# A change to a kernel

A Trainium2 kernel in raw Bass for eight cores. Each change is traced through the code before it is run; then its result is given, and at the end why.

## The inputs

From the reference program:

~~~python
D_MODEL = 1024
BATCH = 4
SEQ = 4096
DEPTH = 4
DEC_BATCH = 8
DEC_SEQ = 32
PAST_LEN = 2048
CHUNK = 64
N_MIXERS = 4
EXPAND = 2
D_INNER = EXPAND * D_MODEL
MLP_BLOCK = 128
MLP_GROUPS = 8
MLP_GROUP_W = D_INNER // MLP_GROUPS
SCONV_W = 3
CCONV_W = 31
POOL_WINDOWS = (2, 4, 8, 16)
POOL_GROUPS = len(POOL_WINDOWS)
POOL_GROUP_W = D_INNER // POOL_GROUPS
POOL_HIST = max(POOL_WINDOWS) - 1
EPS = 1e-6
kernel_name = "hybrid_streaming_encoder_step"
def setup_inputs(seed: int = 0) -> dict:
    key = jax.random.key(seed)
    ks = jax.random.split(key, 32)
    f32 = jnp.float32
    D, E = D_MODEL, D_INNER
    def nrm(k, shape, scale=1.0):
        return jax.random.normal(k, shape, f32) * scale
    return {
        "x_prompt": nrm(ks[0], (BATCH, SEQ, D)),
        "x_sample": nrm(ks[1], (DEC_BATCH, DEC_SEQ, D)),
        "state_conv_b": nrm(ks[2], (DEC_BATCH, SCONV_W - 1, E)),
        "state_conv_c": nrm(ks[3], (DEC_BATCH, CCONV_W - 1, E), 0.5),
        "state_pool_d": nrm(ks[4], (DEC_BATCH, POOL_HIST, E)),
        "c_prompt": nrm(ks[5], (BATCH, D)),
        "c_sample": nrm(ks[6], (DEC_BATCH, D)),
        "w_ada": nrm(ks[7], (DEPTH, D, 3 * D), 0.5 * D ** -0.5),
        "b_ada": nrm(ks[8], (DEPTH, 3 * D), 0.02),
        "g_norm": 1.0 + nrm(ks[9], (DEPTH, D), 0.02),
        "w_in_a": nrm(ks[10], (D, 3 * E), D ** -0.5),
        "ln_a_g": 1.0 + nrm(ks[11], (E,), 0.02),
        "ln_a_b": nrm(ks[12], (E,), 0.02),
        "w_s_a": nrm(ks[13], (MLP_GROUPS, MLP_BLOCK, MLP_BLOCK), MLP_BLOCK ** -0.5),
        "b_s_a": 1.0 + nrm(ks[14], (MLP_GROUPS, MLP_BLOCK), 0.02),
        "w_out_a": nrm(ks[15], (E, D), E ** -0.5),
        "w_in_b": nrm(ks[16], (D, 4 * E), D ** -0.5),
        "w_conv_b": nrm(ks[17], (SCONV_W, E), SCONV_W ** -0.5),
        "w_out_b": nrm(ks[18], (E, D), E ** -0.5),
        "w_in_c": nrm(ks[19], (D, 3 * E), D ** -0.5),
        "w_conv_c": nrm(ks[20], (CCONV_W, E), CCONV_W ** -0.5),
        "b_conv_c": nrm(ks[21], (E,), 0.02),
        "ln_c_g": 1.0 + nrm(ks[22], (E,), 0.02),
        "ln_c_b": nrm(ks[23], (E,), 0.02),
        "w_out_c": nrm(ks[24], (E, D), E ** -0.5),
        "w_in_d": nrm(ks[25], (D, 2 * E), D ** -0.5),
        "w_pool_d": nrm(ks[26], (POOL_GROUPS, POOL_GROUP_W, POOL_GROUP_W), POOL_GROUP_W ** -0.5),
        "scale_pool_d": 1.0 + nrm(ks[27], (E,), 0.1),
        "w_out_d": nrm(ks[28], (E, D), E ** -0.5),
        "g_final": 1.0 + nrm(ks[29], (D,), 0.02),
    }
~~~

## The kernel

This version passes the check below. Parts that the changes do not touch are left out, as marked.

~~~python
import numpy as np
import concourse.bass as bass
import concourse.mybir as mybir
from concourse.bass_utils import run_bass_kernel_spmd
F32 = mybir.dt.float32
BF16 = mybir.dt.bfloat16
ALU = mybir.AluOpType
AF = mybir.ActivationFunctionType
AX = mybir.AxisListType.X
XY = mybir.AxisListType.XY
D = 1024
E = 2048
EPS = 1e-6
HALO = 50
XTRA = 128 - HALO
NPA = 1024
NCOL = (HALO + NPA, NPA + 32)
LATE = 30
HOFF = (XTRA, 0)
XCOL = (XTRA + NCOL[0], NCOL[1])
HEAD_K = 4
NSLOT = 8
GW = 1120
HIST = {1: 2, 2: 30, 3: 15}
# ... lines 25 to 31 stand in the diff
_o = 0
for _n, _w in CST:
    CST_OFF[_n] = (_o, _w)
    _o += _w
CST_W = _o
CST_HEAD = 16 + 32 + 96
def span(g, late):
    o = LATE if g == 0 and late else 0
    return HOFF[g] + o, NCOL[g] - o
def v3(v, a):
    return v.rearrange("p (a b) -> p a b", a=a)
def eorder(l):
    return [e for e in range(16) if e not in LAST[l]] + list(LAST[l])
class Signal:
    def __init__(self, nc, name, known):
        self.sem = nc.alloc_semaphore(name)
        self.n = 0
        self.at = {}
        self.known = known.get(name, {})
    def tick(self, *key, by=1):
        self.n += by
        self.at[key] = self.n
        return by
    def __getitem__(self, key):
        return self.known.get(key if isinstance(key, tuple) else (key,), 1)
class Pair:
# ... lines 58 to 63 left out
    def take(self, key):
        self.turn ^= 1
        self.slot[key] = self.turn
        before = self.held.get(self.turn)
        self.held[self.turn] = key
        return self.turn, before
    def of(self, key):
        return self.known["slot"].get(key, 0)
    def emptied(self, key, signals):
        name, value = self.known["out"].get(key, ("act", 1))
# ... lines 74 to 76 left out
        self.sem = [nc.alloc_semaphore("ring_%d" % i) for i in range(NSLOT)]
# ... lines 78 to 88 left out
        free, place, count, after, k = list(range(NSLOT)), {}, [0] * NSLOT, {}, 0
# ... lines 90 to 112 left out
def build_program(known):
    nc = bass.Bass("TRN2", target_bir_lowering=False)
    def din(name, shape):
        return nc.dram_tensor(name, list(shape), F32, kind="ExternalInput").ap()
    def dout(name, shape):
        return nc.dram_tensor(name, list(shape), F32, kind="ExternalOutput").ap()
# ... lines 119 to 134 left out
    yp = dout("yp", [8, 128, 2048])
# ... lines 136 to 147 left out
    ps = Pair(known["psum"])
    ring = Ring(nc, known["ring"])
    dma_sem = {}
    def landing(name):
        if name not in dma_sem:
            dma_sem[name] = nc.alloc_semaphore("in_" + name)
        return dma_sem[name]
# ... lines 155 to 168 left out
    gfT = cv("gf")
# ... lines 170 to 173 left out
    xt = [v3(sb("xa_sb", 8 * XCOL[0]), 8), v3(sb("xb_sb", 8 * XCOL[1]), 8)]
    hT = v3(sb("hT", 4 * XCOL[0], BF16), 8)
    ysT = v3(sb("ysT", 8 * NCOL[0], BF16), 16)
# ... lines 177 to 180 left out
    onesD = sb("onesD", 16, BF16)
    onesE = sb("onesE", 16, BF16)
    sel = sb("sel", 128)
# ... lines 184 to 189 left out
    stat = sb("stat", 36)
# ... lines 191 to 198 left out
    def tf(lo, n):
        assert lo + n <= TMPW
        return tmp[:, lo:lo + n]
    def tb(lo, n):
        assert 2 * lo + n <= 2 * TMPW
        return tmpb[:, 2 * lo:2 * lo + n]
    PS = nc.alloc_psum_tensor("ps", [128, 4096], F32)[:, :]
    PSB = v3(PS, 8)
# ... lines 207 to 210 left out
    def ring_ap(spec):
        i = ring.slot(spec)
        return ringT[:, i * 2048:(i + 1) * 2048]
    def whole(g, sl, late=False):
        return PSB[:, 3 * sl:3 * sl + 3, 0:span(g, late)[1] // 3]
    def pieces(g, sl, late=False):
        W = span(g, late)[1] // 3
# ... lines 218 to 228 left out
    def norm_span(g, l):
        c0 = 0 if (l == 0 and g == 0) else span(g, l > 2)[0]
        n = XCOL[g] - c0
        return c0, n, n // 3
# ... lines 233 to 235 left out
    SCR = {0: 2560, 1: 6528, 3: 8000}
# ... lines 237 to 239 left out
    biasL, biasR, biasRS = tb(LB, 512), tb(RBB, 2048), tb(RBS, 512)
    vn = tb(VN, 2048)
    wr = v3(tb(WR, 1024), 8)
    gbc = tf(GBC, 2048)
    outb = outP[2].rearrange("p a b -> p (a b)").bitcast(BF16)
    gvs, vns, wrs = wrep.bitcast(F32), outb[:, 0:512], v3(outb[:, 512:576], 2)
    w32s = v3(histG.rearrange("p a b -> p (a b)").bitcast(F32)[:, 0:64], 2)
    SO = 24
    fx = stat[:, 0:16]
# ... lines 249 to 255 left out
    def zt0(g, c):
        t = [0, 576, 1152, 1728] if g == 0 else [1056, 528, 0]
        return tb(t[c % len(t)], NCOL[g]), len(t)
# ... lines 259 to 264 left out
    def geo2(g):
        NI = NCOL[g]
# ... lines 267 to 279 left out
    def conv_taps(ci):
        return tb(WD[ci], 1024)
    FOLDS = ((3, 2), (1, 0))
    def fold_specs(q):
        return [("pool", q), ("wT", 2 * q), ("wT", 2 * q + 1)], [("fold", 2 * q), ("fold", 2 * q + 1)]
# ... lines 285 to 295 stand in the diff
            ring.ask(spec)
            h.wait_ge(ring.sem[ring.slot(spec)], ring.landed(spec))
            return ring_ap(spec)
        def slot(key):
            sl, before = ps.take(key)
# ... lines 301 to 310 left out
        def in_pairs(g, w, ci, late):
            ho, n = span(g, late)
            return [(w[:, kc, ci * 128:(ci + 1) * 128], hT[:, kc, ho:ho + n]) for kc in range(8)], n // 3
# ... lines 314 to 317 left out
        def inproj_pair(l, keys, g, ws, late=False):
            sls, before = zip(*[ps.take(k) for k in keys])
            for lo, hi in ((0, HEAD_K), (HEAD_K, 8)):
                for j in range(2):
                    if lo == 0 and before[j] is not None:
                        h.wait_ge(*ps.emptied(before[j], signals))
                    pr, W = in_pairs(g, v3(weights(ws[j][0]), 8) if lo == 0 else v3(ring_ap(ws[j][0]), 8), ws[j][1], late)
                    for kc in range(lo, hi):
                        if j == 0:
                            h.wait_ge(dve.sem, dve["h", g, l, kc])
                        ins = steps(sls[j], W, pr[kc:kc + 1], kc == 0, kc == 7)
                    ins.then_inc(pe.sem, pe.tick(*keys[j], *(() if hi == 8 else ("head",))))
        def norm_sums(g, l, d):
            c0, n, W = norm_span(g, l)
            h.wait_ge(act.sem, act["sq", g, l, d])
            for q in range(3):
                ins = h.matmul(PSB[32 * q:32 * q + 32, 6, 0:W], lhsT=onesD, rhs=hT[:, d, c0 + q * W:c0 + (q + 1) * W],
                               start=(d == 0), stop=(d == 7), skip_group_check=True)
            ins.then_inc(pe.sem, pe.tick("nsum", g, l, d))
        def norm_bc(g, l):
            W = norm_span(g, l)[2]
            sl = slot(("nbc", g, l))
            h.wait_ge(act.sem, act["root", g, l])
            for q in range(3):
                ins = h.matmul(PSB[:, 3 * sl + q, 0:W], lhsT=sel[32 * q:32 * q + 32, :], rhs=tf(QD, W)[32 * q:32 * q + 32, :],
                               start=True, stop=True)
            ins.then_inc(pe.sem, pe.tick("nbc", g, l))
        def ada_mm(l, part):
            specs = [("ada%d" % l, part * 4 + q) for q in range(4)]
            ws = [v3(weights(sp), 8) for sp in specs]
            for kc in range(8):
                for q in range(4):
                    ins = h.matmul(PSB[32 * q:32 * q + 32, 6, 0:256], lhsT=sc32[:, kc, :], rhs=ws[q][:, kc, :],
                                   start=(kc == 0), stop=(kc == 7), skip_group_check=True)
# ... lines 352 to 354 left out
        def ada_tr(l, part, scr, before):
            at = tf(scr, 256)
            if before:
                h.wait_ge(dve.sem, dve[("mod",) + before])
            h.wait_ge(act.sem, act["ada", l, part])
            for b in range(2):
                ins = h.transpose(out=PSB[:, 7, b * 128:(b + 1) * 128], in_=at[:, b * 128:(b + 1) * 128], identity=ident)
            ins.then_inc(pe.sem, pe.tick("adat", l, part))
        def ada_hook(l, g, i):
            tab = ADA.get((l, g), {})
            if i in tab:
                ada_mm(*tab[i])
            if i - 1 in tab:
                ada_tr(*tab[i - 1], SCR[l], tab.get(i - 3))
        def keep_warm(k):
            for _ in range(k):
                ins = h.matmul(PSB[:, 5, 0:256], lhsT=sc32f[:, 0:128], rhs=sc32f, start=True, stop=True)
            ins.then_inc(pe.sem, pe.tick("warm", k))
        def mix_sums():
            h.wait_ge(landing("wsm"), 16)
            h.matmul(PSB[:, 2, 0:256], lhsT=sel[0:32, :], rhs=W32[0:32, :, 0:32], start=True, stop=True).then_inc(pe.sem, pe.tick("mixs"))
            h.wait_ge(dve.sem, dve["wmask"])
            for hf in range(2):
                ins = h.matmul(PSB[:, hf, :], lhsT=sel, rhs=W32[:, hf * 4:(hf + 1) * 4, :], start=True, stop=True)
            ins.then_inc(pe.sem, pe.tick("mixsum"))
        def phase0(g):
# ... lines 381 to 390 left out
            vspec = [("in0", 8 + i, g) for i in range(8)]
            for sp in vspec:
# ... lines 393 to 396 left out
            def front(bi, nqs):
                hc = blocks[bi][0]
                b0 = first_bank if bi == 0 else 0
                for nq in nqs:
                    if bi == 0 and b0 + nq < 6:
                        h.wait_ge(*ps.emptied(ps.held[(b0 + nq) // 3], signals))
                    elif bi == 1 and first_bank == 4:
# ... lines 404 to 410 stand in the diff
                        for kk in range(4):
                            ins = h.matmul(PSB[0:128, b0 + nq, :], lhsT=hT[:, kh * 4 + kk, hc:hc + 128], rhs=w[:, kk, :],
                                           start=(kh == 0 and kk == 0), stop=(kh == 1 and kk == 3))
                        ins.then_inc(pe.sem, pe.tick("v", g, bi, nq, kh))
                        if bi == nb - 1:
                            ring.drop(vspec[nq * 2 + kh], pe.n)
# ... lines 417 to 423 left out
            def back(bi):
                _, _, no, w0 = blocks[bi]
                if bi == 0:
                    h.wait_ge(dve.sem, dve["bias"] if g == 0 else dve["mod", 1, 1])
                    if first_bank == 4:
                        h.wait_ge(act.sem, act["vg", g, 0, 1])
# ... lines 430 to 436 left out
                for bk_ in range(4):
# ... lines 438 to 440 left out
                        h.wait_ge(act.sem, act["wr", g, bi])
                    pv = v3(PSB[:, 4 + bk_, :], 4)
                    for i in range(4):
                        cc = bk_ * 4 + i
                        ins = h.matmul(pv[:, i, 0:no], lhsT=vn[0:128, cc * 128:(cc + 1) * 128], rhs=wr[0:128, cc // 2, w0:w0 + no],
# ... lines 446 to 455 stand in the diff
                h.wait_ge(dve.sem, dve["mix", 1, 2, 3])
                h.wait_ge(act.sem, act["ssq"])
                h.matmul(PSB[:, 7, 0:2], lhsT=qsum, rhs=stat[:, SO:SO + 2], start=True, stop=True).then_inc(pe.sem, pe.tick("sst"))
            def sample_back():
                h.wait_ge(dve.sem, dve["mix", 1, 3, 3])
# ... lines 461 to 483 left out
            h.wait_ge(act.sem, act["vg", g, nb - 1, 1])
# ... lines 485 to 539 left out
        def phase2(g):
            NI, NC, CO, HC, WC, RW = geo2(g)
            W = NC // 3
# ... lines 543 to 638 left out
        def pooled_rows(p):
            specs = [("in3", 4 * p + q) for q in range(4)]
            ws = [v3(weights(sp), 8) for sp in specs]
# ... lines 642 to 649 left out
        def out_phase(l, g):
            W = span(g, l > 1)[1] // 3
# ... lines 652 to 656 left out
            ws = [v3(ring_ap(specs[d]), 16) for d in range(2)]
            for sp in specs[:2]:
                ring.ask(sp)
            for lo, hi in zip(CUTS[l], CUTS[l][1:]):
                for d in range(2):
# ... lines 662 to 664 left out
                    for i in range(lo, hi):
# ... lines 666 to 668 left out
                        ins = steps(first[d], W, [(ws[d][:, e, :], ysT[:, e, 0:nc_])], i == 0, i == 15)
# ... lines 670 to 672 left out
            for d in range(8):
                if d >= 2:
                    w = v3(weights(specs[d]), 16)
                    sl = slot(("o", l, g, d))
                    steps(sl, W, [(w[:, e, :], ysT[:, e, 0:nc_]) for e in order]).then_inc(pe.sem, pe.tick("o", l, g, d))
# ... lines 678 to 683 left out
        def last_out():
            order = eorder(3)
            holder = {}
            ws = [v3(ring_ap(("out3", d, 1)), 16) for d in range(8)]
            for d in range(8):
                ring.ask(("out3", d, 1))
            def unit(q, d, lo=0, hi=16):
                u = 8 * q + d
                if u not in bank:
                    if u % 3 == 0:
                        sl, before = ps.take(("l", u))
                        bank[u] = 3 * sl
                        if u < 6:
                            h.wait_ge(*ps.emptied(before, signals))
                    else:
                        bank[u] = bank[u - 1] + 1
                    if bank[u] in holder:
                        h.wait_ge(*holder[bank[u]])
                    holder[bank[u]] = (dve.sem, dve["res", u])
                if q == 0 and lo == 0:
                    weights(("out3", d, 1))
                for i in range(lo, hi):
# ... lines 706 to 732 stand in the diff
                    for k in range(8):
                        norm_sums(0, 4, k)
                if u == 8:
                    norm_bc(0, 4)
                    for i in range(3):
                        holder[3 * ps.turn + i] = (act.sem, act["bc", 0, 4])
            notes["bank"] = bank
# ... lines 740 to 744 left out
        ada_tr(0, 1, SCR[0], None)
        keep_warm(28)
        ada_mm(0, 0)
        ada_tr(0, 0, SCR[0], (0, 1))
# ... lines 749 to 756 left out
    def scalar(h):
        def warm(fn, key):
            h.activation(out=stat[:, 22:23], in_=neghalf, func=fn).then_inc(act.sem, act.tick("warm", key))
        def square(g, l, d):
            c0, n, _ = norm_span(g, l)
            h.activation(out=hT[:, d, c0:c0 + n], in_=xt[g][:, d, c0:c0 + n], func=AF.Square).then_inc(act.sem, act.tick("sq", g, l, d))
        def root(g, l):
            q96 = tf(QD, norm_span(g, l)[2])[0:96, :]
            h.wait_ge(dve.sem, dve["rec", g, l])
            h.activation(out=q96, in_=q96, func=AF.Sqrt).then_inc(act.sem, act.tick("root", g, l))
        def bc_out(g, l):
# ... lines 768 to 770 left out
            h.activation(out=v3(tf(RB, n), 3), in_=PSB[:, 3 * sl:3 * sl + 3, 0:W], func=AF.Copy).then_inc(act.sem, act.tick("bc", g, l))
# ... lines 772 to 775 left out
        def ada_hook(l, g, i):
            tab = ADA.get((l, g), {})
            if i in tab:
                ada_out(*tab[i], SCR[l])
        def phase0(g):
            for c in range(16):
                sl = ps.of(("u", g, c))
                h.wait_ge(pe.sem, pe["u", g, c])
                h.activation(out=v3(ysT[:, c, 0:NCOL[g]], 3), in_=whole(g, sl), func=AF.Gelu).then_inc(act.sem, act.tick("u", g, c))
# ... lines 785 to 788 left out
            first_bank = known["first_bank"].get(g, 0)
            def front(bi):
                so = (bi % 2) * 10
                b0 = first_bank if bi == 0 else 0
                for hf in range(2):
# ... lines 794 to 801 left out
                    h.activation(out=gv, in_=PS[:, b0 * 512 + hf * 1024:b0 * 512 + (hf + 1) * 1024], func=AF.Gelu,
                                 accum_out=stat[:, so + hf:so + hf + 1]).then_inc(act.sem, act.tick("vg", g, bi, hf))
# ... lines 804 to 806 left out
                    h.activation(out=tb(JK, 1024), in_=gv, func=AF.Square,
                                 accum_out=stat[:, so + 2 + hf * 6:so + 3 + hf * 6]).then_inc(act.sem, act.tick("vsq", g, bi, hf))
                    if bi == nb - 1 and hf == 0:
                        scale_w(bi - 1)
            def scale_w(bi):
                h.wait_ge(pool.sem, pool["rs", g, bi])
                if bi:
                    h.wait_ge(pe.sem, pe["mix", g, bi - 1, 3])
# ... lines 815 to 821 stand in the diff
                h.wait_ge(landing("wss"), 64)
                h.wait_ge(pool.sem, pool["rsS"])
                h.activation(out=wrs, in_=w32s, func=AF.Copy, scale=stat[:, SO + 6:SO + 7]).then_inc(act.sem, act.tick("wrs"))
            for bi in range(nb):
                if g == 1 and bi == 4:
# ... lines 827 to 848 left out
        def phase1(g):
            NC = NCOL[g]
            for c in range(16):
# ... lines 852 to 860 left out
                h.activation(out=v3(ysT[:, c, 0:NC], 3), in_=whole(g, sl), func=AF.Silu).then_inc(act.sem, act.tick("z1", g, c))
# ... lines 862 to 864 left out
        def phase2(g):
            NI, NC, CO, HC, WC, RW = geo2(g)
            W = NC // 3
# ... lines 868 to 874 left out
            def square2(c):
# ... lines 876 to 879 left out
                h.activation(out=tb(SQ, NC), in_=ysT[:, c, 0:NC], func=AF.Square).then_inc(act.sem, act.tick("sq2", g, c))
# ... lines 881 to 893 left out
            def z_out(c):
# ... lines 895 to 898 left out
                h.activation(out=v3(tb(ZS[c % 6], NC), 3), in_=whole(g, sl, True), func=AF.Silu).then_inc(act.sem, act.tick("z2", g, c))
# ... lines 900 to 939 left out
            h.activation(out=tf(FV, W)[0:96, :], in_=tf(FV, W)[0:96, :], func=AF.Sqrt).then_inc(act.sem, act.tick("root2", g))
# ... lines 941 to 953 left out
        def phase3(g):
            NC = span(g, True)[1]
            wd = H3 + (NC if g == 0 else NC + H3)
            for j, c in enumerate(CORDER3):
# ... lines 958 to 962 left out
                if g == 1:
                    h.activation(out=pv[:, 0:H3], in_=outP[3][:, c, :], func=AF.Copy).then_inc(act.sem, act.tick("hist", c))
                    h.activation(out=pv[:, H3 + NPA:2 * H3 + NPA], in_=stT[:, c, HS[3]:HS[3] + H3], func=AF.Copy).then_inc(act.sem, act.tick("hist", c, 1))
# ... lines 966 to 972 left out
                h.activation(out=v3(ysT[:, c, 0:NC], 3), in_=whole(g, sl, True), func=AF.Silu).then_inc(act.sem, act.tick("ys3z", g, c))
# ... lines 974 to 980 left out
        def out_phase(l, g):
# ... lines 982 to 990 left out
            warm((AF.Gelu, AF.Silu, AF.Sigmoid, AF.Silu)[ln], (gn, ln))
        def last_out():
            for d in range(8):
                square(0, 4, d)
            for u in range(28):
                if u < 24:
                    q, d = divmod(u, 8)
# ... lines 998 to 1016 stand in the diff
        for d in range(8):
            h.wait_ge(landing("x0%d" % d), 16)
            square(0, 0, d)
        root(0, 0)
        h.wait_ge(pe.sem, pe["mixsum"])
# ... lines 1022 to 1024 left out
        ada_out(0, 1, SCR[0])
        ada_out(0, 0, SCR[0])
        warm(AF.Gelu, "start")
# ... lines 1028 to 1034 left out
    def vector(h):
        def rec(g, l):
            W = norm_span(g, l)[2]
            q96 = tf(QD, W)[0:96, :]
            h.wait_ge(pe.sem, pe["nsum", g, l, 7])
            h.tensor_scalar_add(out=q96, in0=PSB[0:96, 6, 0:W], scalar1=EPS).then_inc(dve.sem, dve.tick("var", g, l))
            h.wait_ge(dve.sem, dve.n)
            h.reciprocal(out=q96, in_=q96).then_inc(dve.sem, dve.tick("rec", g, l))
        def scale(g, l, d):
            c0, n, _ = norm_span(g, l)
            h.tensor_tensor(out=hT[:, d, c0:c0 + n], in0=xt[g][:, d, c0:c0 + n], in1=tf(RB, n), op=ALU.mult).then_inc(dve.sem, dve.tick("hs", g, l, d))
        def modulate(g, l, d):
            c0, n, _ = norm_span(g, l)
            mv, gs = modv(l), gsv(l)
            h.wait_ge(dve.sem, dve["hs", g, l, d])
            for a, b, sq_ in [(c0, c0 + n, 0)] if g == 0 else [(0, NPA, 0), (NPA, NPA + 32, 1)]:
                h.tensor_scalar(out=hT[:, d, a:b], in0=hT[:, d, a:b], scalar1=gs[:, d, sq_:sq_ + 1], scalar2=mv[:, d, sq_:sq_ + 1],
                                op0=ALU.mult, op1=ALU.add).then_inc(dve.sem, dve.tick("h", g, l, d))
        def ada_add(l, part):
# ... lines 1054 to 1056 left out
            for sq_ in range(2):
                h.tensor_tensor(out=mv[:, 8 * part:8 * part + 8, sq_].rearrange("p (q b) -> p q b", q=4), in0=src[:, :, :, sq_],
                                in1=badaT[:, 8 * part:8 * part + 8, l].rearrange("p (q b) -> p q b", q=4), op=ALU.add).then_inc(dve.sem, dve.tick("mod", l, part))
                if part == 1:
                    h.wait_ge(dve.sem, dve.n)
                    h.scalar_tensor_tensor(out=gsv(l)[:, :, sq_], in0=mv[:, 8:16, sq_], scalar=1.0, in1=gnT[:, :, l],
                                           op0=ALU.add, op1=ALU.mult).then_inc(dve.sem, dve.tick("gs", l))
        def ada_hook(l, g, i):
            tab = ADA.get((l, g), {})
            if i - 1 in tab:
                ada_add(*tab[i - 1])
        def mix_bias():
# ... lines 1069 to 1085 left out
            def rows(out, mh, ml, n, first, key):
# ... lines 1087 to 1089 left out
                else:
                    h.scalar_tensor_tensor(out=out, in0=hi[:, 0:n], scalar=mc(mh), in1=out, op0=ALU.mult, op1=ALU.add).then_inc(dve.sem, dve.tick("row", key, mh))
                h.wait_ge(dve.sem, dve.n)
                h.scalar_tensor_tensor(out=out, in0=lo[:, 0:n], scalar=mc(ml), in1=out, op0=ALU.mult, op1=ALU.add).then_inc(dve.sem, dve.tick("row", key, ml))
# ... lines 1094 to 1101 left out
            for i in range(4):
# ... lines 1103 to 1105 left out
                else:
                    h.scalar_tensor_tensor(out=oL, in0=big4[:, :, i, :], scalar=mc(8 + i), in1=oL, op0=ALU.mult, op1=ALU.add).then_inc(
# ... lines 1108 to 1125 left out
        def phase0(g):
# ... lines 1127 to 1132 left out
            def row_stats(bi):
# ... lines 1134 to 1136 left out
                h.tensor_scalar(out=st(3), in0=st(0), scalar1=st(1), scalar2=1.0 / E, op0=ALU.add, op1=ALU.mult).then_inc(dve.sem, dve.tick("st3", g, bi))
                h.tensor_scalar(out=st(8), in0=st(8), scalar1=st(2), scalar2=None, op0=ALU.add).then_inc(dve.sem, dve.tick("st8", g, bi))
                h.wait_ge(dve.sem, dve["st3", g, bi])
                h.tensor_scalar(out=st(4), in0=st(3), scalar1=st(3), scalar2=-EPS, op0=ALU.mult, op1=ALU.add).then_inc(dve.sem, dve.tick("st4", g, bi))
                h.wait_ge(dve.sem, dve.n)
                h.scalar_tensor_tensor(out=st(5), in0=st(8), scalar=1.0 / E, in1=st(4), op0=ALU.mult, op1=ALU.subtract).then_inc(dve.sem, dve.tick("st5", g, bi))
# ... lines 1143 to 1250 left out
        def phase2(g):
            NI, NC, CO, HC, WC, RW = geo2(g)
            W = NC // 3
# ... lines 1254 to 1314 left out
            def variance():
# ... lines 1316 to 1318 left out
                h.tensor_tensor(out=v, in0=m, in1=m, op=ALU.mult).then_inc(dve.sem, dve.tick("m2", g))
                h.wait_ge(dve.sem, dve.n)
                h.scalar_tensor_tensor(out=v, in0=PSB[0:96, 7, 0:W], scalar=1.0, in1=v, op0=ALU.mult, op1=ALU.subtract).then_inc(dve.sem, dve.tick("v1", g))
                h.wait_ge(dve.sem, dve.n)
                h.tensor_scalar(out=v, in0=v, scalar1=0.0, scalar2=EPS, op0=ALU.max, op1=ALU.add).then_inc(dve.sem, dve.tick("v2", g))
                h.wait_ge(dve.sem, dve.n)
                h.reciprocal(out=v, in_=v).then_inc(dve.sem, dve.tick("var", g))
            def center(c):
# ... lines 1327 to 1330 left out
                h.tensor_tensor(out=tf(TT[c % 3], NC), in0=ysT[:, c, 0:NC], in1=tf(MEAN, NC), op=ALU.subtract).then_inc(dve.sem, dve.tick("ctr", g, c))
            def normalise(c):
# ... lines 1333 to 1336 left out
                h.tensor_tensor(out=t, in0=t, in1=tf(RST, NC), op=ALU.mult).then_inc(dve.sem, dve.tick("n2", g, c))
            def product(c):
                y = ysT[:, c, 0:NC]
                h.wait_ge(act.sem, act["n2", g, c])
                h.tensor_tensor(out=y, in0=y, in1=tb(ZS[c % 6], NC), op=ALU.mult).then_inc(dve.sem, dve.tick("ys", 2, g, c))
# ... lines 1342 to 1365 left out
        def phase3(g):
# ... lines 1367 to 1369 left out
            if g == 1:
                h.wait_ge(dve.sem, dve["h", 1, 3, 7])
                for o in (0, 15):
                    h.tensor_copy(out=sc32[:, :, o:o + 15], in_=hT[:, :, NPA - 15 + 32 * (o // 15):NPA + 32 * (o // 15)]).then_inc(
# ... lines 1374 to 1376 left out
            for j, c in enumerate(CORDER3):
# ... lines 1378 to 1387 left out
                if win == 2:
                    h.tensor_tensor(out=cur, in0=pv, in1=pad[:, PD - 1:PD - 1 + wd], op=ALU.add).then_inc(dve.sem, dve.tick("sum", g, j))
                else:
                    h.tensor_tensor_scan(out=cur, data0=pv, data1=pad[:, PD - win:PD - win + wd], initial=0.0, op0=ALU.add, op1=ALU.subtract).then_inc(
                        dve.sem, dve.tick("sum", g, j))
                dl = tf(DL[j % 2], NC)
                h.wait_ge(dve.sem, dve.n)
                for a, n, sh in ([(0, NC, 0)] if g == 0 else [(0, NPA, 0), (NPA, 32, H3)]):
                    h.scalar_tensor_tensor(out=dl[:, a:a + n], in0=cur[:, H3 + a + sh:H3 + a + sh + n], scalar=1.0 / win,
                                           in1=pv[:, H3 + a + sh:H3 + a + sh + n], op0=ALU.mult, op1=ALU.subtract).then_inc(dve.sem, dve.tick("dl", g, j))
                if g == 0:
                    h.tensor_tensor(out=fx, in0=cur[:, H3 + HL:H3 + HL + 16], in1=invc[:, gq * 16:(gq + 1) * 16], op=ALU.mult).then_inc(dve.sem, dve.tick("fx", j))
# ... lines 1400 to 1405 left out
                h.scalar_tensor_tensor(out=ysT[:, c, 0:NC], in0=dl, scalar=prmT[:, c, 6:7], in1=ysT[:, c, 0:NC], op0=ALU.mult, op1=ALU.mult).then_inc(
                    dve.sem, dve.tick("ys", 3, g, c))
        def out_phase(l, g):
            gate = modv(l)
            xo, nc_ = span(g, l > 1)
            W = nc_ // 3
# ... lines 1412 to 1415 left out
            for d in range(8):
                x = xt[g]
# ... lines 1418 to 1420 left out
                h.scalar_tensor_tensor(out=xv, in0=PSB[:, 3 * sl:3 * sl + 3, 0:W], scalar=gate[:, 16 + d, 0:1], in1=xv,
                                       op0=ALU.mult, op1=ALU.add).then_inc(dve.sem, dve.tick("x", l, g, d))
                if g == 1:
                    xs = x[:, d, NPA:NPA + 32]
                    h.wait_ge(dve.sem, dve.n)
                    h.scalar_tensor_tensor(out=xs, in0=PSB[:, 3 * sl + 2, W - 32:W], scalar=gdiff[:, d:d + 1], in1=xs,
                                           op0=ALU.mult, op1=ALU.add).then_inc(dve.sem, dve.tick("x", l, g, d))
# ... lines 1428 to 1430 left out
                for i in plan.get(d, ()):
                    if i == 0:
                        h.wait_ge(act.sem, act["bc", gn, ln])
                    scale(gn, ln, i)
                    modulate(gn, ln, i)
        def last_out():
            gate = modv(3)
            x = xt[1]
            h.tensor_reduce(out=mk_l, in_=v3(ident, 4), axis=AX, op=ALU.add).then_inc(dve.sem, dve.tick("mk_l"))
# ... lines 1440 to 1465 stand in the diff
                if d == 0:
                    h.wait_ge(act.sem, act["bc", 0, 4])
                xs = xt[0][:, d, c0:c0 + n]
# ... lines 1469 to 1478 stand in the diff
                        rec(0, 4)
                    for i in {8: (0,), 11: (1, 2), 14: (3, 4), 17: (5, 6), 20: (7,)}.get(u, ()):
                        apply_a(i)
                else:
                    if u == 26:
                        rstd(2)
            for d in range(8):
                apply(2, d)
        h.memset(onesD, 1.0 / D).then_inc(dve.sem, dve.tick("onesD"))
        h.memset(onesE, 1.0 / E).then_inc(dve.sem, dve.tick("onesE"))
        h.memset(sel, 1.0 / 32).then_inc(dve.sem, dve.tick("sel"))
# ... lines 1490 to 1501 left out
        h.wait_ge(act.sem, act["bc", 0, 0])
# ... lines 1503 to 1516 left out
    def gpsimd(h):
# ... lines 1518 to 1528 left out
        def ada_hook(l, g, i):
            tab = ADA.get((l, g), {})
            if i in tab:
                refill_ada(*tab[i])
        def phase0(g):
# ... lines 1534 to 1537 left out
            def rsqrt(bi):
                so = (bi % 2) * 10
                h.wait_ge(dve.sem, dve["st5", g, bi])
                h.tensor_tensor(out=stat[:, so + 6:so + 7], in0=stat[:, so + 5:so + 6], in1=neghalf, op=ALU.pow).then_inc(pool.sem, pool.tick("rs", g, bi))
            for bi in range(nb):
                if g == 1 and bi == 4:
                    h.wait_ge(dve.sem, dve["s5"])
                    h.tensor_tensor(out=stat[:, SO + 6:SO + 7], in0=stat[:, SO + 5:SO + 6], in1=neghalf, op=ALU.pow).then_inc(pool.sem, pool.tick("rsS"))
# ... lines 1546 to 1575 left out
        def phase2(g):
# ... lines 1577 to 1580 left out
            for i in range(16):
# ... lines 1582 to 1591 left out
                for n in range(6, 16):
                    r, j = divmod(n, 8)
                    src = G[16 * j:16 * j + 16, r * GW // 2 + CO // 2:r * GW // 2 + CO // 2 + RW]
                    h.dma_start(out=R[64 * r:64 * r + 64, j, 0:RW], in_=bass.AP(src.tensor, src.offset, [list(src.ap[0]), [1, 4], [1, RW]])).then_inc(
# ... lines 1596 to 1631 left out
    def sync(h):
        def phase0(g):
            if g == 0:
# ... lines 1635 to 1642 left out
                for d in range(8):
                    h.dma_start(out=xt[1][:, d, :], in_=x_in[1][d]).then_inc(landing("x1%d" % d), 16)
                for q in range(4):
                    h.dma_start(out=w32s[32 * q:32 * q + 32, :, :], in_=ws_d.rearrange("p (a i) -> p a i", a=8)[0:32, 2 * q:2 * q + 2, 0:32]).then_inc(landing("wss"), 16)
            else:
# ... lines 1648 to 1652 left out
                for q in range(4):
                    h.dma_start(out=vrows[:, 512 * q:512 * q + 512], in_=gvs[32 * q:32 * q + 32, :]).then_inc(landing("vrows"), 16)
# ... lines 1655 to 1659 left out
        def phase2(g):
            NI, NC, CO, HC, WC, RW = geo2(g)
            def spread(i):
                ci = i % 2
                R = v3(tb(RBUF[ci], 4480), 8)
                G = tb(GB[ci], GW)
# ... lines 1666 to 1668 left out
                for j in range(6):
                    src = G[16 * j:16 * j + 16, CO // 2:CO // 2 + RW]
                    h.dma_start(out=R[0:64, j, 0:RW], in_=bass.AP(src.tensor, src.offset, [list(src.ap[0]), [1, 4], [1, RW]])).then_inc(
                        landing("shift_sp%d" % ci), 16)
            def gather(c):
                ci = c % 2
                Y = v3(tb(YB[ci], 2 * HC), 2)
                h.wait_ge(act.sem, act["cv", g, c])
                for hf in range(2):
                    h.dma_start(out=v3(ysT[64 * hf:64 * hf + 64, c, 0:NC], 2), in_=Y[:, hf, :]).then_inc(landing("back%d" % ci), 16)
# ... lines 1679 to 1685 left out
            for hf in range(2):
                h.wait_ge(dve.sem, dve["fold", qa, 3, hf])
                h.dma_start(out=w_dram["wpv"][2 * qa + hf], in_=ring_ap(("fold", 2 * qa + hf))).then_inc(landing("folded%d" % hf), 16)
            for hf in range(2):
                h.wait_ge(act.sem, act["fold", qb, 3, hf])
# ... lines 1691 to 1708 stand in the diff
        for d in range(8):
            h.dma_start(out=xt[0][:, d, :], in_=x_in[0][d]).then_inc(landing("x0%d" % d), 16)
        h.dma_start(out=W32.rearrange("p a b -> p (a b)"), in_=ws_d).then_inc(landing("wsm"), 16)
        phase0(0)
        phase0(1)
# ... lines 1714 to 1723 left out
        h.wait_ge(landing("y_act"), 32)
# ... lines 1725 to 1734 left out
def kernel(**inp):
# ... lines 1736 to 1772 left out
    for i in range(8):
# ... lines 1774 to 1779 left out
        tab = np.zeros((4, 16), np.float32)
# ... lines 1781 to 1809 left out
~~~

## The check

Each version is built for the chip and then run in the instruction-level simulator with its race detector on. The run must end, and the outputs must be finite and agree with the reference within bounds. A version can fail by a data race, a semaphore race, a deadlock, NaN or inf, wrong values, a read of memory that it has not written, or a refusal by the build. The simulator fills memory that was never written with NaN and refuses most reads of bytes that still belong to an earlier tile. The race detector takes semaphore waits and drains, with what follows from them, as order. Queue order serves between TensorE's matmuls and transposes, except in the row-tile case below; on another engine it does not order a compute instruction's write after an earlier compute instruction's read, whatever the distance. It also counts as data races, when nothing orders them, two engines on one PSUM bank and 32-partition quadrant, reads included; two matmuls from different row tiles of one tiling mode into one bank and quadrant; and two Pool instructions in which different Q7 cores both read or both write the same 16 partitions, the cores being counted from each operand's start partition. A wait on an engine's compute instruction covers its earlier compute instructions. Most reads of SBUF or PSUM bytes last written under another tensor's name are refused, padding included.

## Change 1, to the kernel above

~~~diff
--- before.py
+++ after.py
@@ -25,7 +25,7 @@
 HS = {1: 0, 2: 2, 3: 32}
 CUTS = {0: (0, 10, 16), 1: (0, 10, 16), 2: (0, 8, 11, 13, 16), 3: (0, 10, 16)}
 LAST = {0: (12, 13, 14, 15), 1: (12, 13, 14, 15), 2: (12, 13, 14, 15), 3: (0, 1, 2, 3)}
-ADA = {(0, 0): {12: (0, 2)}, (0, 1): {1: (1, 0), 3: (1, 1)}, (1, 0): {1: (1, 2), 3: (2, 2), 5: (2, 0)},
+ADA = {(0, 0): {12: (0, 2)}, (0, 1): {1: (1, 0), 5: (1, 1)}, (1, 0): {1: (1, 2), 3: (2, 2), 5: (2, 0)},
        (1, 1): {1: (2, 1), 3: (3, 0), 5: (3, 1)}, (3, 0): {3: (3, 2)}}
 CST = [("c", 16), ("gn", 32), ("bada", 96), ("gf", 8), ("maskc", 1), ("invc", 64), ("prm", 128), ("st", 16 * 47)]
 CST_OFF = {}
@@ -285,11 +285,14 @@
     PV, SM, DL, PD, H3 = (0, 1152, 2304), (3456, 4608), (5760, 6848), 16, 15
     CORDER3 = [c for gq in (3, 2, 1, 0) for c in range(4 * gq, 4 * gq + 4)]
     pooled = tf(8512, 512)
-    WL = NCOL[1] // 3
-    QL = WL // 4
-    sd_l, bd_l, mk_l = tf(1600, QL), tf(1728, WL), tf(2112, 4)
-    def sq_l(d):
-        return tb(2176 + 192 * d, WL)
+    LCOL = ((0, 448), (448, 400), (848, 208))
+    mk_l = tf(1536, 4)
+    def sd_l(q):
+        return tf(1600, LCOL[q][1] // 4)
+    def bd_l(q):
+        return tf(1728, LCOL[q][1])
+    def sq_l(q, d):
+        return tb(2176 + 224 * d, LCOL[q][1])
     def tensor(h):
         bank = {}
         def weights(spec):
@@ -404,7 +407,7 @@
                         h.wait_ge(*ps.emptied(ps.held[nq // 3], signals))
                     elif bi:
                         h.wait_ge(act.sem, act["vg", g, bi - 1, nq // 2])
-                    if g == 1 and bi == 3 and nq == 2:
+                    if g == 1 and bi == 3 and nq == 1:
                         h.wait_ge(act.sem, act["sg"])
                     for kh in range(2):
                         w = v3(weights(vspec[nq * 2 + kh]) if bi == 0 else ring_ap(vspec[nq * 2 + kh]), 4)
@@ -446,10 +449,10 @@
                                        start=False, stop=True, skip_group_check=True)
                     ins.then_inc(pe.sem, pe.tick("mix", g, bi, bk_))
             def sample_front():
-                h.wait_ge(act.sem, act["vg", 1, 2, 1])
+                h.wait_ge(act.sem, act["vg", 1, 2, 0])
                 for kc in range(8):
                     for nq in range(4):
-                        ins = h.matmul(PSB[32 * nq:32 * nq + 32, 2, :], lhsT=hT[:, kc, NPA:NPA + 32], rhs=v3(ring_ap(vspec[nq * 2 + kc // 4]), 4)[:, kc % 4, :],
+                        ins = h.matmul(PSB[32 * nq:32 * nq + 32, 1, :], lhsT=hT[:, kc, NPA:NPA + 32], rhs=v3(ring_ap(vspec[nq * 2 + kc // 4]), 4)[:, kc % 4, :],
                                        start=(kc == 0), stop=(kc == 7), skip_group_check=True)
                 ins.then_inc(pe.sem, pe.tick("sv"))
             def sample_stats():
@@ -706,27 +709,28 @@
                     e = order[i]
                     if u == 0:
                         h.wait_ge(dve.sem, dve["ys", 3, 1, e])
-                    ins = h.matmul(PSB[:, bank[u], 0:WL], lhsT=ws[d][:, e, :], rhs=ysT[:, e, q * WL:(q + 1) * WL], start=(i == 0), stop=(i == 15))
+                    ins = h.matmul(PSB[:, bank[u], 0:LCOL[q][1]], lhsT=ws[d][:, e, :], rhs=ysT[:, e, LCOL[q][0]:sum(LCOL[q])], start=(i == 0), stop=(i == 15))
                 ins.then_inc(pe.sem, pe.tick("l", u, *(() if hi == 16 else ("head",))))
             def sums(q, d):
                 h.wait_ge(act.sem, act["lsq", q, d])
                 if q and d == 0:
                     h.wait_ge(dve.sem, dve["lvar", q - 1])
+                QL = LCOL[q][1] // 4
                 for r in range(4):
-                    ins = h.matmul(PSB[32 * r:32 * r + 32, 7, 0:QL], lhsT=onesD, rhs=sq_l(d)[:, r * QL:(r + 1) * QL],
+                    ins = h.matmul(PSB[32 * r:32 * r + 32, 7, 0:QL], lhsT=onesD, rhs=sq_l(q, d)[:, r * QL:(r + 1) * QL],
                                    start=(d == 0), stop=(d == 7), skip_group_check=True)
                 ins.then_inc(pe.sem, pe.tick("lsum", q, d))
             def bc(q):
                 h.wait_ge(act.sem, act["lroot", q])
                 h.wait_ge(dve.sem, dve["lapp", q - 1, 7] if q else dve["var", 0, 4])
-                h.matmul(PSB[:, 6, 0:WL], lhsT=sel, rhs=bd_l, start=True, stop=True).then_inc(pe.sem, pe.tick("lbc", q))
+                h.matmul(PSB[:, 6, 0:LCOL[q][1]], lhsT=sel, rhs=bd_l(q), start=True, stop=True).then_inc(pe.sem, pe.tick("lbc", q))
             for d in range(6):
                 unit(0, d, 0, 12)
             for u in range(28):
                 if u < 24:
                     unit(u // 8, u % 8, 12 if u < 6 else 0)
-                if u >= 11 and (u - 11) % 8 == 0:
-                    bc((u - 11) // 8)
+                if u in (11, 20, 27):
+                    bc((11, 20, 27).index(u))
                 if u >= 3 and u - 3 < 24:
                     sums((u - 3) // 8, (u - 3) % 8)
                 if u == 5:
@@ -815,7 +819,7 @@
                 h.activation(out=wr, in_=W32, func=AF.Copy, scale=stat[:, (bi % 2) * 10 + 6:(bi % 2) * 10 + 7]).then_inc(act.sem, act.tick("wr", g, bi))
             def sample_front():
                 h.wait_ge(pe.sem, pe["sv"])
-                h.activation(out=gvs, in_=PSB[:, 2, :], func=AF.Gelu, accum_out=stat[:, SO:SO + 1]).then_inc(act.sem, act.tick("sg"))
+                h.activation(out=gvs, in_=PSB[:, 1, :], func=AF.Gelu, accum_out=stat[:, SO:SO + 1]).then_inc(act.sem, act.tick("sg"))
                 h.wait_ge(act.sem, act.n)
                 h.activation(out=tb(JK, 512), in_=gvs, func=AF.Square, accum_out=stat[:, SO + 1:SO + 2]).then_inc(act.sem, act.tick("ssq"))
             def sample_scale():
@@ -998,19 +1002,19 @@
                     if q:
                         h.wait_ge(pe.sem, pe["lsum", q - 1, d])
                     h.wait_ge(dve.sem, dve["res", u])
-                    h.activation(out=sq_l(d), in_=xt[1][:, d, q * WL:(q + 1) * WL], func=AF.Square).then_inc(act.sem, act.tick("lsq", q, d))
+                    h.activation(out=sq_l(q, d), in_=xt[1][:, d, LCOL[q][0]:sum(LCOL[q])], func=AF.Square).then_inc(act.sem, act.tick("lsq", q, d))
                 if u >= 10 and (u - 10) % 8 == 0:
                     q = (u - 10) // 8
                     h.wait_ge(dve.sem, dve["lspread", q])
-                    h.activation(out=bd_l, in_=bd_l, func=AF.Sqrt).then_inc(act.sem, act.tick("lroot", q))
+                    h.activation(out=bd_l(q), in_=bd_l(q), func=AF.Sqrt).then_inc(act.sem, act.tick("lroot", q))
                 if u == 5:
                     root(0, 4)
                 if u == 8:
                     bc_out(0, 4)
             for d in (3, 7):
                 h.wait_ge(dve.sem, dve["lapp", 2, d])
-                h.dma_start(out=yp[d - 1:d + 1, :, NPA + 2 * WL:NPA + 3 * WL - 32].rearrange("d p n -> p d n"),
-                            in_=xt[1][:, d - 1:d + 1, 2 * WL:3 * WL - 32]).then_inc(landing("y_act"), 16)
+                h.dma_start(out=yp[d - 1:d + 1, :, NPA + LCOL[2][0]:2 * NPA].rearrange("d p n -> p d n"),
+                            in_=xt[1][:, d - 1:d + 1, LCOL[2][0]:NPA]).then_inc(landing("y_act"), 16)
         h.wait_ge(landing("cst0"), 16)
         h.wait_ge(dve.sem, dve["sc0"])
         h.activation(out=sc32[:, :, 0:2], in_=cT, func=AF.Silu).then_inc(act.sem, act.tick("silu_c"))
@@ -1440,26 +1444,28 @@
             def residual(u):
                 q, d = divmod(u, 8)
                 bank = known["bank"].get(u, 0)
+                c0, WL = LCOL[q]
                 h.wait_ge(pe.sem, pe["l", u])
                 for a, b, sq_ in ([(0, WL, 0)] if q < 2 else [(0, WL - 32, 0), (WL - 32, WL, 1)]):
-                    xs = x[:, d, q * WL + a:q * WL + b]
+                    xs = x[:, d, c0 + a:c0 + b]
                     h.scalar_tensor_tensor(out=xs, in0=PSB[:, bank, a:b], scalar=gate[:, 16 + d, sq_:sq_ + 1], in1=xs,
                                            op0=ALU.mult, op1=ALU.add).then_inc(dve.sem, dve.tick("res", u))
                 ps.out[("l", u - u % 3)] = ("dve", dve.n)
             def rstd(q):
                 h.wait_ge(pe.sem, pe["lsum", q, 7])
-                h.tensor_scalar_add(out=sd_l, in0=PSB[:, 7, 0:QL], scalar1=EPS).then_inc(dve.sem, dve.tick("lvar", q))
+                sd, bd, QL = sd_l(q), bd_l(q), LCOL[q][1] // 4
+                h.tensor_scalar_add(out=sd, in0=PSB[:, 7, 0:QL], scalar1=EPS).then_inc(dve.sem, dve.tick("lvar", q))
                 h.wait_ge(dve.sem, dve.n)
-                h.reciprocal(out=sd_l, in_=sd_l).then_inc(dve.sem, dve.tick("lrec", q))
+                h.reciprocal(out=sd, in_=sd).then_inc(dve.sem, dve.tick("lrec", q))
                 h.wait_ge(dve.sem, dve.n)
                 if q:
                     h.wait_ge(pe.sem, pe["lbc", q - 1])
-                h.tensor_tensor(out=v3(bd_l, 4), in0=bass.AP(sd_l.tensor, sd_l.offset, [list(sd_l.ap[0]), [0, 4], [1, QL]]),
+                h.tensor_tensor(out=v3(bd, 4), in0=bass.AP(sd.tensor, sd.offset, [list(sd.ap[0]), [0, 4], [1, QL]]),
                                 in1=bass.AP(mk_l.tensor, mk_l.offset, [list(mk_l.ap[0]), [1, 4], [0, QL]]), op=ALU.mult).then_inc(dve.sem, dve.tick("lspread", q))
             def apply(q, d):
-                xs = x[:, d, q * WL:(q + 1) * WL]
+                xs = x[:, d, LCOL[q][0]:sum(LCOL[q])]
                 h.wait_ge(pe.sem, pe["lbc", q])
-                h.scalar_tensor_tensor(out=xs, in0=xs, scalar=gfT[:, d:d + 1], in1=PSB[:, 6, 0:WL], op0=ALU.mult, op1=ALU.mult).then_inc(
+                h.scalar_tensor_tensor(out=xs, in0=xs, scalar=gfT[:, d:d + 1], in1=PSB[:, 6, 0:LCOL[q][1]], op0=ALU.mult, op1=ALU.mult).then_inc(
                     dve.sem, dve.tick("lapp", q, d))
             def apply_a(d):
                 c0, n, _ = norm_span(0, 4)
@@ -1469,10 +1475,13 @@
                 h.scalar_tensor_tensor(out=xs, in0=xs, scalar=gfT[:, d:d + 1], in1=tf(RB, n), op0=ALU.mult, op1=ALU.mult).then_inc(dve.sem, dve.tick("ya", d))
             for u in range(28):
                 if u < 24:
-                    if u >= 12 and (u - 12) % 8 < 4:
+                    if 12 <= u < 16:
                         for k in range(2):
-                            apply((u - 12) // 8, 2 * ((u - 12) % 8) + k)
+                            apply(0, 2 * (u - 12) + k)
                     residual(u)
+                    if u >= 21:
+                        for d in ((0, 1, 2), (3, 4, 5), (6, 7))[u - 21]:
+                            apply(1, d)
                     if u >= 10 and (u - 10) % 8 == 0:
                         rstd((u - 10) // 8)
                     if u == 5:
@@ -1691,18 +1700,17 @@
                 h.dma_start(out=w_dram["wpv"][2 * qb + hf], in_=ring_ap(("fold", 2 * qb + hf))).then_inc(landing("folded%d" % hf), 16)
         def last_out():
             for u in range(24):
-                if u >= 12 and (u - 12) % 8 < 4:
-                    q, d = (u - 12) // 8, 2 * ((u - 12) % 8) + 1
+                for q, d in {12: [(0, 1)], 13: [(0, 3)], 14: [(0, 5)], 15: [(0, 7)], 21: [(1, 1)], 22: [(1, 3), (1, 5)], 23: [(1, 7)]}.get(u, ()):
                     h.wait_ge(dve.sem, dve["lapp", q, d])
-                    h.dma_start(out=yp[d - 1:d + 1, :, NPA + q * WL:NPA + (q + 1) * WL].rearrange("d p n -> p d n"),
-                                in_=xt[1][:, d - 1:d + 1, q * WL:(q + 1) * WL]).then_inc(landing("y"), 16)
+                    h.dma_start(out=yp[d - 1:d + 1, :, NPA + LCOL[q][0]:NPA + sum(LCOL[q])].rearrange("d p n -> p d n"),
+                                in_=xt[1][:, d - 1:d + 1, LCOL[q][0]:sum(LCOL[q])]).then_inc(landing("y"), 16)
                 for i in {8: (0,), 11: (1, 2), 14: (3, 4), 17: (5, 6), 20: (7,)}.get(u, ()):
                     h.wait_ge(dve.sem, dve["ya", i])
                     h.dma_start(out=yp[i][:, 0:NPA], in_=xt[0][:, i, XTRA + HALO:XCOL[0]]).then_inc(landing("y"), 16)
             for d in (1, 5):
                 h.wait_ge(dve.sem, dve["lapp", 2, d])
-                h.dma_start(out=yp[d - 1:d + 1, :, NPA + 2 * WL:NPA + 3 * WL - 32].rearrange("d p n -> p d n"),
-                            in_=xt[1][:, d - 1:d + 1, 2 * WL:3 * WL - 32]).then_inc(landing("y"), 16)
+                h.dma_start(out=yp[d - 1:d + 1, :, NPA + LCOL[2][0]:2 * NPA].rearrange("d p n -> p d n"),
+                            in_=xt[1][:, d - 1:d + 1, LCOL[2][0]:NPA]).then_inc(landing("y"), 16)
             h.wait_ge(dve.sem, dve["lapp", 2, 7])
             h.dma_start(out=ysm.rearrange("d p n -> p d n"), in_=xt[1][:, :, NPA:NPA + 32]).then_inc(landing("y"), 16)
         h.dma_start(out=cst[:, 0:CST_HEAD], in_=cst_d[:, 0:CST_HEAD]).then_inc(landing("cst0"), 16)
~~~

### Trace

1. Hunks in order.
 - `ADA`: entry (0,1) moves `(1,1)` from hook index 3 to 5. It touches PSUM banks 6 and 7, `tf(SCR[0])`, and the `ada`, `adat` and `mod` signals.
 - Scratch: `WL`, `QL` go; `LCOL` gives three unequal column ranges; `mk_l`, `sd_l`, `bd_l`, `sq_l` move or resize in `tmp`.
 - TensorE `front`: the `sg` wait moves from `nq == 2` to `nq == 1`.
 - TensorE `sample_front`: bank 2 becomes bank 1, and the wait `vg 1,2,1` becomes `vg 1,2,0`.
 - TensorE `last_out`: widths follow `LCOL`; `bc` runs at u = 11, 20, 27 (was 11, 19, 27).
 - ScalarE: `sample_front` reads bank 1; last squares, roots and stores follow `LCOL`.
 - VectorE: `residual`, `rstd`, `apply` follow `LCOL`; `apply(1, d)` moves to u = 21 to 23, after `residual`.
 - SyncE: stores are re-timed and resized.

2. `ADA`, by index. On TensorE, `if i in tab: ada_mm(*tab[i])`, then `if i - 1 in tab: ada_tr(*tab[i - 1], SCR[l], tab.get(i - 3))`. Old table {1, 3}:
 - i=1 runs `ada_mm(1,0)`.
 - i=2 runs `ada_tr(1,0)` with `tab.get(-1)` = None.
 - i=3 runs `ada_mm(1,1)`.
 - i=4 runs `ada_tr(1,1)` with `tab.get(1)` = (1,0), so it waits on `dve["mod",1,0]`.

 New table {1, 5}:
 - i=2 is as before.
 - i=5 runs `ada_mm(1,1)`.
 - i=6 runs `ada_tr(1,1)` with `tab.get(3)` = None. The branch `if before:` is skipped, so the wait on `dve["mod",1,0]` is gone.

 The other tables (1,0) and (1,1) keep a spacing of 2, which is what the `i - 3` lookup assumes.

3. What did that wait protect? `ada_tr` writes `PSB[:, 7, b * 128:(b + 1) * 128]`, columns 0 to 255 of bank 7, all four quadrants. `ada_add` on VectorE then adds `src[:, :, :, sq_]` to `badaT` and ticks `("mod", l, part)`. The definition of `src` stands in lines left out, but `("mod",) + before` is awaited right before the transposes, and the transposed bank is the only product `adat` announces. So the old wait ordered VectorE's read of bank 7 for (1,0) before the transposes for (1,1). VectorE's own hook calls `ada_add(1,0)` at i=2.

4. Does another printed wait order them? `ada_tr(1,1)` still has `h.wait_ge(act.sem, act["ada", l, part])`. ScalarE's `ada_out(1,1)` takes its input from bank 6, made by `ada_mm(1,1)`; its body is left out, but bank 6 and `tf(SCR[0])` pass between TensorE and ScalarE only, so nothing in that hand-over needs VectorE. `ada_mm` prints only `weights(sp)`, a wait on the ring's landing.

5. Between i=2 and i=6 TensorE runs `u` units in phase 0. Their slots are emptied by ScalarE's Gelu, which prints only `h.wait_ge(pe.sem, pe["u", g, c])`. The `h` values of group 1 come from `modulate` calls planned in an earlier `out_phase`, before `ada_add(1,0)` in VectorE's order. The wait `dve["mod", 1, 1]` in `back(0)` comes after both transposes. No printed wait carries `mod 1,0` to TensorE before i=6.

6. Could the distance make it safe in practice? Could be in time: VectorE probably finishes `ada_add(1,0)` within the four hook indices, so values would likely be right. The detector however counts only waits and drains and what follows from them, and the Trainium skill's page "PSUM — Partial Sum Buffer" says a TensorE write against a VectorE access on one bank and quadrant is a collision that the chip does not arbitrate. Elapsed time closes nothing here; a bank-7 conflict stands on the printed lines.

7. `LCOL`: 448 + 400 + 208 = 1056 = `NCOL[1]`; starts 0, 448, 848 chain. A 448-column fp32 output is 1792 bytes, within a 2 KiB bank. Quarters are 112, 100, 52, all exact. In `residual`, q=2 splits at 208 - 32 = 176, and 848 + 176 = 1024 = `NPA`, where the sample columns begin. Correct.

8. Scratch: `sd_l` spans at most 1600 to 1712, `bd_l` 1728 to 2176, `sq_l` 2176 + 224·8 = 3968. Each `sq_l` is at most 448 bf16 in 224 words, so neighbours do not overlap. `mk_l` is 1536 to 1540, clear of these. The region 3712 to 3968 lies in `SM[0]`, which VectorE used in phase 3; ScalarE squares only after `dve["res", u]`, which covers earlier VectorE work. The constants `RB` and `QD` are left out, so overlap with them cannot be added up.

9. Last phase order. `bc(1)` at u=20 waits `lroot 1`, from `lspread 1` at VectorE u=18, which needs `lsum 1,7`, issued at TensorE u=18. It also waits `lapp 0,7` from VectorE u=15. `apply(1,*)` starts at u=21 after `residual(21)`, and TensorE issues `bc(1)` before `unit(21)`, so there is no cycle. `bc(2)` at u=27 waits `lapp 1,7` (u=23) and `lroot 2`, whose `rstd(2)` at u=26 needs only `lbc 1` and `lsum 2,7`. Bank 6 is rewritten only after the applies that read it.

10. Reused scratch: `sq_l(q, d)` is rewritten after `pe["lsum", q - 1, d]`; `bd` after `pe["lbc", q - 1]`. Both waits survive, and equal bases make the ranges nested.

11. Stores: SyncE sends (1,1) at 21 after applies 0 and 1, (1,3) and (1,5) at 22 after applies 3 and 5 respectively, (1,7) at 23. Four stores for q=1, as before, so the `y` total is unchanged. The last store is 1872 to 2048 from 848 to 1024, 176 columns each side.

12. Sample bank: half 0 of `vg` reads banks 0 and 1, so `vg 1,2,0` frees bank 1; block 3's `nq == 1` then waits `sg` before rewriting it. Does that cycle? It would if TensorE issued block 3's `nq` 1 before `sample_front`, or ScalarE read block 3's half 0 before `sg`. The call order stands in lines left out, so this remains open and does not carry the verdict.

13. Weighing: the late phase is consistent, and the sample move is consistent if its calls come before block 3. The lost `mod 1,0` wait is a definite removal with no replacement printed, and it is met in phase 0 of group 1, during the input units. The forecast is a data race on PSUM bank 7 between VectorE's read in `ada_add(1,0)` and TensorE's transposes for (1,1). The remaining doubt is a hidden wait that orders the two.

Verdict before the run: it fails with a data race (chance of passing: 14 in 100).

### Result

The version failed with a data race.

~~~text
PsumBankConflict: PSUM bank conflict (core 0): PE WRITE(ps) and the earlier DVE READ(ps) both use PSUM bank 7, partitions 0-31, and nothing orders them: the earlier instruction is DVE instruction #224 and engine PE is only synchronized with DVE instructions through #222.
Prior Instruction I-19216 : DVE TensorTensor out=[dt.float32@modT_set+49:[[192, 128], [2, 8]]] in=[dt.float32@ps_set+3585:[[4096, 128], [32, 4], [128, 2]], dt.float32@cst_sb_set+49:[[1097, 128], [4, 8]]] op=AluOpType.add  update:S[dve]++1
Current Instruction I-2507 :  PE Matmult out=[dt.float32@ps_set+3584:[[4096, 128], [1, 128]]] in=[dt.float32@ident_set:[[128, 128], [1, 128]], dt.float32@tmp_set+2560:[[9856, 128], [1, 128]]] start_tensor_calc=True stop_tensor_calc=True is_transpose=True tile_size=(128, 128) tile_position=(0, 0) 
~~~

## Trying a fix

Steps 2 and 3 found this fault. DVE #224 is the second `mod` addition of `ada_add(1,0)`, reading bank 7; PE I-2507 is the first transpose of `ada_tr(1,1)`, ordered only through #222. The lookup must also reach the entry four indices back.

~~~diff
--- before.py
+++ after.py
@@ -369,5 +369,5 @@
                 ada_mm(*tab[i])
             if i - 1 in tab:
-                ada_tr(*tab[i - 1], SCR[l], tab.get(i - 3))
+                ada_tr(*tab[i - 1], SCR[l], tab.get(i - 3, tab.get(i - 5)))
         def keep_warm(k):
             for _ in range(k):
~~~

At i=6 the lookup now falls back from index 3 to index 1 and returns (1,0), so TensorE waits for both `mod` additions before the transposes. Tables spaced by two give the same result as before. VectorE's additions need only transposes issued at i=2, so no cycle arises from this wait. The risk left is a hidden second fault: the call order around the sample's bank 1, or left-out scratch offsets against the longer `sq_l`. Chance of passing: 77 in 100.

The patched version passed the check.

The run confirms that the restored wait on `mod 1,0` is enough for the check; the patched version was not run on a chip. It cures the fault and keeps the move of `(1, 1)` to index 5, giving up only freedom for the transposes to pass that addition. The lookup still assumes distances of two or four: a gap of three or six would drop the wait again.

## Why change 1 failed

The deciding rule is the race detector's: two engines on one PSUM bank and 32-partition quadrant need an order from waits or drains. The Trainium skill's PSUM page agrees that the chip does not arbitrate such accesses. Before the change, the two entries stood two indices apart, so `tab.get(i - 3)` found (1,0) at i=4 and made the wait. A chip could be harmed, though four hook indices lie between; not run there.

The trace in hindsight. Steps 2 and 3 decided the case and hold. Step 3 inferred what `ada_add` reads, as the definition of `src` is left out; the message confirms it. Steps 4 and 5 rested partly on left-out lines, the body of `ada_out` and the plan of `modulate`; the reported sync bears out their conclusion. The overlap left open in step 8 and the call order in step 12 are settled in the simulator: the patched version keeps that scratch layout and bank 1. The trace did not examine the `v` matmuls that may reach bank 7 against the read for (1,1); the check passes on the patched version there too.

To carry over. When entries of a schedule table move, run every lookup that derives a neighbour from a fixed index distance: a missed key can silently drop a wait that guarded a shared PSUM bank.
